# A change to a kernel

A Trainium2 kernel in Tile for eight cores. Each change is traced through the code before it is run; then its result is given, and at the end why.

## The reference

~~~python
import math
import jax, jax.numpy as jnp
from jax import lax
import numpy as np
D_MODEL = 1024
BATCH = 1
SEQ = 1024
DEPTH = 1
SSM_GROUP = 16
SSM_WIDTH = D_MODEL // 2
SSM_GROUPS = SSM_WIDTH // SSM_GROUP
SSM_STATE = 64
CONV_WIDTH = D_MODEL
CONV_K = 3
D_FF = 4 * D_MODEL
NORM_EPS = 1e-6
DT_MIN = 1e-3
DT_MAX = 1e-1
SPLIT_SIZES = (SSM_WIDTH, CONV_WIDTH, CONV_WIDTH, CONV_WIDTH, D_MODEL, D_MODEL)
IN_COLS = sum(SPLIT_SIZES)
SPLIT_POINTS = tuple(int(v) for v in np.cumsum(SPLIT_SIZES)[:-1])
kernel_name = "hybrid_s5_shortconv_gated_block"
def rmsnorm(x, g):
    xf = x.astype(jnp.float32)
    var = jnp.mean(xf * xf, axis=-1, keepdims=True)
    return (xf * lax.rsqrt(var + NORM_EPS) * g.astype(jnp.float32)).astype(x.dtype)
def _ssm_combine(e1, e2):
    a1r, a1i, b1r, b1i = e1
    a2r, a2i, b2r, b2i = e2
    ar = a1r * a2r - a1i * a2i
    ai = a1r * a2i + a1i * a2r
    br = a2r * b1r - a2i * b1i + b2r
    bi = a2r * b1i + a2i * b1r + b2i
    return (ar, ai, br, bi)
def s5_branch(u, lam_re, lam_im, log_dt, b_re, b_im, c_re, c_im, d_skip):
    f32 = jnp.float32
    bsz, seq, _ = u.shape
    uf = u.astype(f32).reshape(bsz, seq, SSM_GROUPS, SSM_GROUP)
    lr = lam_re.astype(f32)
    li = lam_im.astype(f32)
    dt = jnp.exp(log_dt.astype(f32))[:, None]
    mag = jnp.exp(lr * dt)
    ab_re = mag * jnp.cos(li * dt)
    ab_im = mag * jnp.sin(li * dt)
    er = ab_re - 1.0
    ei = ab_im
    den = lr * lr + li * li
    q_re = (er * lr + ei * li) / den
    q_im = (ei * lr - er * li) / den
    br = b_re.astype(f32)
    bi = b_im.astype(f32)
    bb_re = q_re[..., None] * br - q_im[..., None] * bi
    bb_im = q_re[..., None] * bi + q_im[..., None] * br
    bu_re = jnp.einsum('gnc,bsgc->bsgn', bb_re, uf)
    bu_im = jnp.einsum('gnc,bsgc->bsgn', bb_im, uf)
    a_re = jnp.broadcast_to(ab_re[None, None], (1, seq, SSM_GROUPS, SSM_STATE))
    a_im = jnp.broadcast_to(ab_im[None, None], (1, seq, SSM_GROUPS, SSM_STATE))
    _, _, s_re, s_im = lax.associative_scan(_ssm_combine, (a_re, a_im, bu_re, bu_im), axis=1)
    y = (jnp.einsum('gcn,bsgn->bsgc', c_re.astype(f32), s_re)
         - jnp.einsum('gcn,bsgn->bsgc', c_im.astype(f32), s_im))
    y = y + d_skip.astype(f32).reshape(SSM_GROUPS, SSM_GROUP) * uf
    return y.reshape(bsz, seq, SSM_WIDTH)
def causal_short_conv(v, w, b):
    seq = v.shape[1]
    vp = jnp.pad(v, ((0, 0), (CONV_K - 1, 0), (0, 0)))
    out = b
    for k in range(CONV_K):
        out = out + w[k] * vp[:, k:k + seq]
    return out
def mixer_block(xn, w_in, b_in, lam_re, lam_im, log_dt, b_re, b_im, c_re, c_im, d_skip,
                w_glu_a, w_glu_b, conv_w, conv_b, w_conv_out, w_out):
    proj = jnp.einsum('bsd,de->bse', xn, w_in) + b_in
    u_ssm, c_bgate, c_cgate, c_val, g_ssm, g_conv = jnp.split(proj, SPLIT_POINTS, axis=-1)
    y_ssm = s5_branch(u_ssm, lam_re, lam_im, log_dt, b_re, b_im, c_re, c_im, d_skip).astype(xn.dtype)
    z = jax.nn.gelu(y_ssm)
    y_a = jnp.einsum('bse,ed->bsd', z, w_glu_a) * jax.nn.sigmoid(jnp.einsum('bse,ed->bsd', z, w_glu_b))
    y_b = jnp.einsum('bse,ed->bsd', c_bgate * causal_short_conv(c_cgate * c_val, conv_w, conv_b), w_conv_out)
    merged = jax.nn.sigmoid(g_ssm) * y_a + jax.nn.sigmoid(g_conv) * y_b
    return jnp.einsum('bsd,de->bse', merged, w_out)
def squared_relu_mlp(xn, w_ff1, w_ff2):
    h = jax.nn.relu(jnp.einsum('bsd,df->bsf', xn, w_ff1))
    return jnp.einsum('bsf,fd->bsd', h * h, w_ff2)
def setup_float32(seed: int = 0) -> dict:
    key = jax.random.key(0)
    ks = jax.random.split(key, 24)
    L, D, G, N, C = DEPTH, D_MODEL, SSM_GROUPS, SSM_STATE, SSM_GROUP
    nrm = jax.random.normal
    x = nrm(ks[0], (BATCH, SEQ, D), jnp.float32)
    norm_mix_g = 1.0 + 0.02 * nrm(ks[1], (L, D), jnp.float32)
    w_in = nrm(ks[2], (L, D, IN_COLS), jnp.float32) * D ** -0.5
    b_in = 0.02 * nrm(ks[3], (L, IN_COLS), jnp.float32)
    n_idx = jnp.arange(N, dtype=jnp.float32)
    lam_re = -0.5 + 0.01 * nrm(ks[4], (L, G, N), jnp.float32)
    lam_im = math.pi * n_idx[None, None, :] + 0.01 * nrm(ks[5], (L, G, N), jnp.float32)
    log_dt = jax.random.uniform(ks[6], (L, G), jnp.float32, math.log(DT_MIN), math.log(DT_MAX))
    ssm_b_re = nrm(ks[7], (L, G, N, C), jnp.float32) * (2.0 * C) ** -0.5
    ssm_b_im = nrm(ks[8], (L, G, N, C), jnp.float32) * (2.0 * C) ** -0.5
    ssm_c_re = nrm(ks[9], (L, G, C, N), jnp.float32) * (2.0 * N) ** -0.5
    ssm_c_im = nrm(ks[10], (L, G, C, N), jnp.float32) * (2.0 * N) ** -0.5
    ssm_d = 1.0 + 0.1 * nrm(ks[11], (L, SSM_WIDTH), jnp.float32)
    w_glu_a = nrm(ks[12], (L, SSM_WIDTH, D), jnp.float32) * SSM_WIDTH ** -0.5
    w_glu_b = nrm(ks[13], (L, SSM_WIDTH, D), jnp.float32) * SSM_WIDTH ** -0.5
    conv_w = nrm(ks[14], (L, CONV_K, CONV_WIDTH), jnp.float32) * CONV_K ** -0.5
    conv_b = 0.02 * nrm(ks[15], (L, CONV_WIDTH), jnp.float32)
    w_conv_out = nrm(ks[16], (L, CONV_WIDTH, D), jnp.float32) * CONV_WIDTH ** -0.5
    w_out = nrm(ks[17], (L, D, D), jnp.float32) * D ** -0.5
    norm_mlp_g = 1.0 + 0.02 * nrm(ks[18], (L, D), jnp.float32)
    w_ff1 = nrm(ks[19], (L, D, D_FF), jnp.float32) * D ** -0.5
    w_ff2 = nrm(ks[20], (L, D_FF, D), jnp.float32) * D_FF ** -0.5
    norm_final_g = 1.0 + 0.02 * nrm(ks[21], (D,), jnp.float32)
    return {"x": x, "norm_mix_g": norm_mix_g, "w_in": w_in, "b_in": b_in,
            "lam_re": lam_re, "lam_im": lam_im, "log_dt": log_dt,
            "ssm_b_re": ssm_b_re, "ssm_b_im": ssm_b_im, "ssm_c_re": ssm_c_re, "ssm_c_im": ssm_c_im,
            "ssm_d": ssm_d, "w_glu_a": w_glu_a, "w_glu_b": w_glu_b,
            "conv_w": conv_w, "conv_b": conv_b, "w_conv_out": w_conv_out, "w_out": w_out,
            "norm_mlp_g": norm_mlp_g, "w_ff1": w_ff1, "w_ff2": w_ff2, "norm_final_g": norm_final_g}
def reference_float32(x, norm_mix_g, w_in, b_in, lam_re, lam_im, log_dt, ssm_b_re, ssm_b_im, ssm_c_re, ssm_c_im,
              ssm_d, w_glu_a, w_glu_b, conv_w, conv_b, w_conv_out, w_out, norm_mlp_g, w_ff1, w_ff2,
              norm_final_g):
    h = x
    for l in range(DEPTH):
        xn = rmsnorm(h, norm_mix_g[l])
        h = h + mixer_block(xn, w_in[l], b_in[l], lam_re[l], lam_im[l], log_dt[l],
                            ssm_b_re[l], ssm_b_im[l], ssm_c_re[l], ssm_c_im[l], ssm_d[l],
                            w_glu_a[l], w_glu_b[l], conv_w[l], conv_b[l], w_conv_out[l], w_out[l])
        xn = rmsnorm(h, norm_mlp_g[l])
        h = h + squared_relu_mlp(xn, w_ff1[l], w_ff2[l])
    return rmsnorm(h, norm_final_g)
_drawn_inputs = setup_float32
def setup_float32(seed=0):
    import zlib
    import numpy as np
    out = dict(_drawn_inputs(seed))
    spreads = {}
    factors = {'norm_mix_g': 2.848,
     'b_in': 3.038,
     'lam_re': 64.0,
     'lam_im': 36.264,
     'log_dt': 37.088,
     'ssm_b_re': 51.328,
     'ssm_b_im': 50.624,
     'ssm_c_re': 50.64,
     'ssm_c_im': 50.968,
     'conv_b': 21.055,
     'norm_mlp_g': 12.02,
     'norm_final_g': 7.613,
     'ssm_d': 8.0}
    for name, (base, spread) in spreads.items():
        noise = np.random.default_rng([zlib.crc32(name.encode()), seed]).standard_normal(out[name].shape)
        drawn = base * np.exp(spread * noise) if base else spread * noise
        out[name] = __import__('jax').numpy.asarray(drawn.astype(out[name].dtype))
    for name, factor in factors.items():
        out[name] = (out[name] * factor).astype(out[name].dtype)
    return out
def setup_inputs():
    return {k: jnp.asarray(v).astype(jnp.bfloat16) for k, v in setup_float32(0).items()}
def reference(**inputs):
    out = reference_float32(**{k: v.astype(jnp.float32) for k, v in inputs.items()})
    return jax.tree.map(lambda v: v.astype(jnp.bfloat16), out)
~~~

## The kernel

This version passes the check below. Parts that the changes do not touch are left out, as marked.

~~~python
import contextlib
import concourse.bass as bass
import concourse.tile as tile
from concourse import mybir
from concourse.libnrt import (
    PhysicalAddress,
    get_dma_mask_from_physical,
    logical_to_physical_core_id,
)
from concourse.masks import make_identity
BF = mybir.dt.bfloat16
F32 = mybir.dt.float32
AF = mybir.ActivationFunctionType
OP = mybir.AluOpType
POOL = mybir.EngineType.Pool
ORDERED = {mybir.EngineType.SP, mybir.EngineType.PE, mybir.EngineType.Activation, mybir.EngineType.DVE, POOL}
EPS = 1e-6
MAGIC = 12582912.0
TWO_PI = 6.283185307179586
KEEP = {
    "x_own", "cols", "g_fin", "w_ga", "w_gb", "w_co", "w_o", "w_f1", "x_tl", "pairs", "z_mine", "z_all",
    "c_mine", "c_all", "g_mine", "g_all", "xg", "ident", "sqrt_eps", "colt",
}
def input_shard_spec():
    every = ("core_a", "core_b", "hbm")
    return {
        "lam_re": (None, every, None),
        "lam_im": (None, every, None),
        "log_dt": (None, every),
        "ssm_b_re": (None, every, None, None),
        "ssm_b_im": (None, every, None, None),
        "ssm_c_re": (None, every, None, None),
        "ssm_c_im": (None, every, None, None),
        "ssm_d": (None, every),
        "conv_w": (None, None, every),
        "conv_b": (None, every),
        "w_ff1": (None, None, "hbm"),
        "w_ff2": (None, "hbm", None),
    }
def _peer(arm, rank):
    lg = arm.logical - arm.logical % 8 + rank
    phys = logical_to_physical_core_id(lg, arm.node_id_4, trn_type="TRN2")
    pa = PhysicalAddress.from_phys(phys)
    return pa, get_dma_mask_from_physical(arm.pa.phys, phys)
def kernel(tc: tile.TileContext, ins: dict, outs: list) -> None:
    nc = tc.nc
    out = outs[0]
    v, s, g, te, sy = nc.vector, nc.scalar, nc.gpsimd, nc.tensor, nc.sync
    pid = sy.partition_id()
    pid_g = g.partition_id()
    with (
        tc.tile_pool(name="sb", bufs=1) as sb,
        tc.tile_pool(name="ps", bufs=1, space=bass.MemoryType.PSUM) as pp,
        contextlib.ExitStack() as early_stack,
    ):
        early = early_stack.enter_context(tc.tile_pool(name="early", bufs=1))
        def T(name, shape, dt=BF):
            return (sb if name in KEEP else early).tile(shape, dt, name=name)
        def PS(tag, shape, dt, bufs):
            return pp.tile(shape, dt, name=tag, tag=tag, bufs=bufs)
# ... lines 61 to 63 left out
        w_in = T("w_in", [128, 8, 704])
        rows = T("rows", [16, 128])
        rowt = T("rowt", [22, 128])
        ldt = T("ldt", [128, 4])
        cnat = T("cnat", [64, 2, 2, 64])
        ynat = T("ynat", [128, 2, 4, 16])
# ... lines 70 to 75 left out
        w_o = T("w_o", [128, 8, 1024])
        w_f1 = T("w_f1", [128, 8, 2048])
        z_mine = T("z_mine", [128, 4, 128])
        z_all = T("z_all", [128, 4, 128])
        c_mine = T("c_mine", [128, 8, 128])
        c_all = T("c_all", [128, 8, 128])
        g_mine = T("g_mine", [128, 2, 8, 128])
        g_all = T("g_all", [128, 8, 2, 128])
        cols = T("cols", [128, 16], F32)
        colt = T("colt", [128, 22], F32)
        g_mix = lambda k: cols[:, k : k + 1]
        lam_re, lam_im = cols[:, 8:12], cols[:, 12:16]
        tcol = lambda i: colt[:, i : i + 1]
        xT_own = [T("xT_own%d" % i, [128, 2, 128]) for i in range(4)]
        xT = [T("xT%d" % i, [128, 8, 2, 128]) for i in range(4)]
        xg = T("xg", [128, 8, 128])
        diag = T("diag", [128, 128])
        ssq = T("ssq", [128, 2], F32)
        rstd = T("rstd", [128, 1], F32)
        warm = T("warm", [128, 512])
        ident = T("ident", [128, 128])
# ... lines 97 to 99 left out
        sqrt_eps = T("sqrt_eps", [128, 1], F32)
        V0, V1, V2, V3, V4, V5, V6, V7, NK = 0, 9, 18, 26, 34, 42, 50, 51, 52
        kv = T("kv", [128, NK], F32)
# ... lines 103 to 114 left out
        def load_lam(e, i, nm):
            e.dma_start(
                out=rows[8 + 4 * i : 12 + 4 * i, :].rearrange("g (h n) -> g h n", h=2),
                in_=ins[nm][0].unsqueeze(1).to_broadcast([4, 2, 64]),
            )
        load_lam(s, 0, "lam_re")
        load_lam(s, 1, "lam_im")
        s.dma_start(out=rows[0:8, :], in_=ins["norm_mix_g"][0].rearrange("(k p) -> k p", p=128))
        s.dma_start(out=ldt[:], in_=ins["log_dt"][0].partition_broadcast(128))
        sy.dma_start(out=x_own[:], in_=xsrc[:, bass.ds(pid, 1), :])
        def load_w(i, base):
            sy.dma_start(
                out=w_in[:, :, 64 + 128 * i : 192 + 128 * i],
                in_=wsrc[:, :, bass.ds(pid * 128 + base, 128)],
            )
        sy.dma_start(out=w_in[:, :, 0:64], in_=wsrc[:, :, bass.ds(pid * 64, 64)])
        load_w(1, 1536)
        sy.dma_start(out=rowt[0:8, :], in_=ins["norm_mlp_g"][0].rearrange("(k p) -> k p", p=128))
        sy.dma_start(out=rowt[13:16, :], in_=ins["conv_w"][0])
        sy.dma_start(out=rowt[16:17, :], in_=ins["conv_b"][:, :])
        for i, cn in enumerate(("ssm_c_re", "ssm_c_im")):
            sy.dma_start(
                out=cnat[:, i, :, :],
                in_=ins[cn][0].rearrange("g c n -> (g c) n").unsqueeze(1).to_broadcast([64, 2, 64]),
            )
        for i, bn in enumerate(("ssm_b_re", "ssm_b_im")):
            for h in range(2):
                sy.dma_start(out=ynat[64 * h : 64 * h + 64, i, :, :], in_=ins[bn][0].rearrange("g n c -> n g c"))
        def load_rowt():
            g.dma_start(
                out=rowt[17:21, :].rearrange("g (t a) -> g t a", t=8),
                in_=ins["ssm_d"][0].rearrange("(g a) -> g a", a=16).unsqueeze(1).to_broadcast([4, 8, 16]),
            )
            g.dma_start(
                out=rowt[11:13, :],
                in_=ins["b_in"][0, 3584:5632].rearrange("(r i p) -> i r p", i=2, p=128)[:, bass.ds(pid_g, 1), :],
            )
            g.dma_start(
                out=rowt[21:22, :].rearrange("o (h n) -> o h n", h=2),
                in_=ins["b_in"][0:1, bass.ds(pid_g * 64, 64)].unsqueeze(1).to_broadcast([1, 2, 64]),
            )
            g.dma_start(
                out=rowt[8:11, :],
                in_=ins["b_in"][0, 512:3584].rearrange("(i r p) -> i r p", i=3, p=128)[:, bass.ds(pid_g, 1), :],
            )
        def load_tail():
            for n in range(4):
                a = slice(256 * n, 256 * n + 256)
                g.dma_start(
                    out=x_tl[32 * n : 32 * n + 32, :, :],
                    in_=xsrc[:, bass.ds(pid_g, 1), a].rearrange("(b q) o d -> q b (o d)", b=4),
                )
                g.dma_start(out=g_fin[32 * n : 32 * n + 32, :], in_=ins["norm_final_g"][a].partition_broadcast(32))
        def touch(t):
            g.memset(t, 0.0)
        def load_late_w_in():
            touch(w_in[0:1, 0, 320:321])
            load_w(2, 2560)
            load_w(0, 512)
            sy.dma_start(out=w_in[:, :, 448:704], in_=wsrc[:, :, bass.ds(pid * 256 + 3584, 256)])
        def load_glu():
            for dst, name in ((w_gb, "w_glu_b"), (w_ga, "w_glu_a")):
                src = ins[name][0].rearrange("(r g a) d -> g r a d", r=8, g=4)
                for gi in range(4):
                    sy.dma_start(out=dst[:, gi, :], in_=src[gi])
        def load_k8(dst, name, gate):
            src = ins[name][0].rearrange("(k p) d -> p k d", p=128)
            for k in range(8):
                if gate:
                    touch(dst[0:1, k, 0:1])
                sy.dma_start(out=dst[:, k, :], in_=src[:, k, :])
        f1src = ins["w_ff1"][0].rearrange("(k p) f -> p k f", p=128)
        def load_f1(n, gate):
            for i in range(n[0], n[1]):
                h, k = divmod(i, 8)
                a = slice(1024 * h, 1024 * h + 1024)
                if gate:
                    g.memset(w_f1[0:1, k, a.start : a.start + 1], 0.0)
                sy.dma_start(out=w_f1[:, k, a], in_=f1src[:, k, a])
        def xTh(half, k):
            return xT[k % 4][:, 4 * half : 4 * half + 4, k // 4, :]
        def project(half, col):
            ps = PS("mm", [128, 512], F32, 5)
            for k in range(8):
                te.matmul(ps[:], w_in[:, k, col : col + 128], xTh(half, k), start=k == 0, stop=k == 7)
            return ps
        p4 = lambda ps: ps[:].rearrange("p (t c) -> p t c", t=4)
        def gate(ps, half, i):
            s.activation(g_mine[:, i, 4 * half : 4 * half + 4, :], p4(ps), AF.Sigmoid, bias=tcol(11 + i))
        cg = T("cg", [128, 8, 128])
        cb_ = T("cbg", [128, 8, 128])
        halves = [slice(0, 4), slice(4, 8)]
        def conv_gate(half, ps):
            s.activation(cg[:, halves[half], :], p4(ps), AF.Identity, bias=tcol(9))
        def conv_value(half, ps):
            v.scalar_tensor_tensor(out=vbuf[:, 2 + 4 * half : 6 + 4 * half, :], in0=p4(ps), scalar=tcol(10), in1=cg[:, halves[half], :], op0=OP.add, op1=OP.mult)
        def conv_out_gate(half):
            ps = project(half, 64)
            s.activation(cb_[:, halves[half], :], p4(ps), AF.Identity, bias=tcol(8))
        dt_t, lrdt, theta, turns = small("dt_t"), small("lrdt"), small("theta"), small("turns")
        f1, f8, f8r, rho = small("f1"), small("f8"), small("f8r"), small("rho")
        den, dn2 = small("den"), small("dn2")
        cyc = T("cyc", [128, 4, NK], F32)
        cyr = T("cyr", [128, 4, NK], F32)
        ex = T("ex", [128, 4, NK], F32)
# ... lines 220 to 233 left out
        C3 = TWO_PI - C1 - C2
        pair_of = lambda t: t.unsqueeze(2).to_broadcast([128, 4, 2])
        per_col = lambda t: t[:].unsqueeze(2).to_broadcast([128, 4, NK])
        per_group = lambda t: t[:].unsqueeze(1).to_broadcast([128, 4, NK])
        def ts(o, i, a, op0, b=None, op1=None):
            if op1 is None:
                v.tensor_scalar(out=o, in0=i, scalar1=a, scalar2=None, op0=op0)
            else:
                v.tensor_scalar(out=o, in0=i, scalar1=a, scalar2=b, op0=op0, op1=op1)
        def reduce_angle(c):
            v.scalar_tensor_tensor(out=theta[:], in0=turns[:], scalar=-c, in1=theta[:], op0=OP.mult, op1=OP.add)
        def rot_fraction(i):
            v.scalar_tensor_tensor(out=rot[:, i], in0=rot[:, i], scalar=-MAGIC, in1=base[:], op0=OP.add, op1=OP.subtract)
        def rot_sine(i):
            s.activation(rot[:, i], rot[:, i], AF.Sin, scale=-W2PI, bias=rb[:, i : i + 1])
        def cmul(e, out_t, n, x1, x2, v1, v2, tag):
            t1 = early.tile([128, 4, n, 16], F32, name=tag + "1", tag=tag + "1", bufs=1)
            t2 = early.tile([128, 4, n, 16], F32, name=tag + "2", tag=tag + "2", bufs=1)
            for tt, xx, vi in ((t1, x1, v1), (t2, x2, v2)):
                a = xx.unsqueeze(2).to_broadcast([128, 4, n, 16])
                b = pwr[:, :, vi : vi + n].unsqueeze(3).to_broadcast([128, 4, n, 16])
                e.tensor_tensor(out=tt[:], in0=a, in1=b, op=OP.mult)
            e.tensor_tensor(out=fl(out_t), in0=fl(t1), in1=fl(t2), op=OP.add)
        def warm_up(n):
            for _ in range(n):
                te.matmul(psw_[:], warm[:, 0:128], warm[:], start=True, stop=True)
        with tc.collective(
            replica_groups=[list(range(8))],
            shared_outs=[t[:] for t in xT] + [z_all[:], c_all[:], g_all[:]],
            sems=7,
        ) as cc:
            s_x = cc.sems[0:4]
            s_z, s_c, s_g = cc.sems[4:7]
            v.memset(warm[:], 0.0)
            v.memset(pw_exp[:], -0.5)
            make_identity(nc, ident[:])
            iota = lambda o, pat, base: g.iota(o, pattern=pat, base=base, channel_multiplier=0, allow_small_or_imprecise_dtypes=True)
            iota(kv[:, 0:18].rearrange("p (a b) -> p a b", a=2), [[0, 2], [1, 9]], 0)
            iota(kv[:, 18:34].rearrange("p (a b) -> p a b", a=2), [[0, 2], [1, 8]], 1)
            iota(kv[:, 34:50].rearrange("p (a b) -> p a b", a=2), [[0, 2], [-1, 8]], 7)
            iota(cidx[:], [[1, 128]], 0)
            v.memset(kv[:, 50:52], 1.0)
            phases = [(0.25, 0.5), (0.5, 0.75), (0.5, 0.25), (0.75, 0.5), (0.25, 0.0), (0.5, 0.25), (0.25, 0.25), (0.0, 0.0)]
            edges = [V0, V1, V2, V3, V4, V5, V6, V7, NK]
            for i, (a, b) in enumerate(phases):
                v.memset(ph[0:64, edges[i] : edges[i + 1]], a)
                v.memset(ph[64:128, edges[i] : edges[i + 1]], b)
# ... lines 281 to 299 left out
            xo = x_own[:, 0, :]
            s.activation(cg[:, 0:4].rearrange("p t c -> p (t c)"), xo[:, 512:1024], AF.Square, scale=1.0 / 32, accum_out=ssq[:, 1:2])
            v.scalar_tensor_tensor(
                out=cb_[:, 0:4].rearrange("p t c -> p (t c)"),
                in0=xo[:, 0:512],
                scalar=1.0 / 1024,
                in1=xo[:, 0:512],
                op0=OP.mult,
                op1=OP.mult,
                accum_out=ssq[:, 0:1],
            )
            s.activation(dt_t[:], ldt[:], AF.Exp)
            v.scalar_tensor_tensor(out=rstd[:], in0=ssq[:, 0:1], scalar=EPS, in1=ssq[:, 1:2], op0=OP.add, op1=OP.add)
            g.tensor_tensor(out=rstd[:], in0=rstd[:], in1=pw_exp[:, 0:1], op=OP.pow)
            v.tensor_tensor(out=theta[:], in0=lam_im, in1=dt_t[:], op=OP.mult)
            v.tensor_tensor(out=lrdt[:], in0=lam_re, in1=dt_t[:], op=OP.mult)
            pxg = [PS("mm", [128, 4, 128], BF, 5) for _ in range(2)]
            for k in range(8):
                te.transpose(pxg[k // 4][:, k % 4, :], xo[:, 128 * k : 128 * k + 128], ident[:])
            warm_up(2)
            ts(turns[:], theta[:], 1.0 / TWO_PI, OP.mult, MAGIC, OP.add)
            ts(turns[:], turns[:], -MAGIC, OP.add)
            reduce_angle(C1)
            reduce_angle(C2)
            v.tensor_scalar(out=diag[:], in0=ident[:], scalar1=rstd[:, 0:1], scalar2=None, op0=OP.mult)
            pf = [PS("tp", [128, 4, 128], F32, 3) for _ in range(2)]
            for k in range(8):
                te.matmul(pf[k // 4][:, k % 4, :], xo[:, 128 * k : 128 * k + 128], diag[:], start=True, stop=True)
            for i in range(4):
                v.tensor_scalar(out=xT_own[i][:, 0, :], in0=pf[0][:, i, :], scalar1=g_mix(i), scalar2=None, op0=OP.mult)
                s.activation(xT_own[i][:, 1, :], pf[1][:, i, :], AF.Copy, scale=g_mix(4 + i))
                inc = cc.remote_dma_broadcast_einops(xT[i][:], xT_own[i][:], remote_sem=s_x[i], repeat="R p k c -> S p R k c")
                cc.wait_inc(s_x[i], inc, acquire=[xT[i][:]])
            load_late_w_in()
            load_glu()
            load_k8(w_co, "w_conv_out", False)
            pcs = [PS("tp", [128, 64], BF, 3) for _ in range(2)]
            for i in range(2):
                te.transpose(pcs[i][:], cnat[:, i].rearrange("p h n -> p (h n)"), ident[0:64, 0:64])
            warm_up(5)
            pst = PS("tp", [128, 22], BF, 3)
            te.transpose(pst[:], rowt[:], ident[0:22, 0:22])
            warm_up(2)
            reduce_angle(C3)
            s.activation(rho[:], lrdt[:], AF.Exp, scale=8.0)
            v.tensor_tensor(out=ex[:], in0=per_col(lrdt), in1=per_group(kv), op=OP.mult)
            s.activation(ex[:], ex[:], AF.Exp)
            ts(f1[:], theta[:], 1.0 / TWO_PI, OP.mult, -0.5, OP.max)
            ts(f1[:], f1[:], 0.5, OP.min, 8.0, OP.mult)
            ts(f8r[:], f1[:], MAGIC, OP.add)
            ts(f8r[:], f8r[:], -MAGIC, OP.add)
            v.tensor_sub(f8[:], f1[:], f8r[:])
            ts(f1[:], f1[:], 0.125, OP.mult)
            g.tensor_tensor(
                out=base[:],
                in0=f8[:].unsqueeze(2).to_broadcast([128, 4, 128]),
                in1=cidx[:].unsqueeze(1).to_broadcast([128, 4, 128]),
                op=OP.mult,
            )
            v.tensor_tensor(out=cyc[:], in0=per_col(f1), in1=per_group(kv), op=OP.mult)
            v.tensor_tensor(out=cyc[:], in0=cyc[:], in1=per_group(ph), op=OP.add)
            ts(cyr[:], cyc[:], MAGIC, OP.add)
            v.scalar_tensor_tensor(out=cyc[:], in0=cyr[:], scalar=-MAGIC, in1=cyc[:], op0=OP.add, op1=OP.subtract)
            for i in range(2):
                s.activation(xc[:, i].rearrange("p g c -> p (g c)"), pcs[i][:], AF.Copy)
            s.activation(cyc[:], cyc[:], AF.Sin, scale=-6.2831845)
            v.tensor_copy(colt[:], pst[:])
            for k in range(8):
                s.activation(xg[:, k, :], pxg[k // 4][:, k % 4, :], AF.Copy, scale=tcol(k))
            v.tensor_tensor(out=den[:], in0=lam_re, in1=lam_re, op=OP.mult)
            v.tensor_tensor(out=dn2[:], in0=lam_im, in1=lam_im, op=OP.mult)
            v.tensor_tensor(out=den[:], in0=den[:], in1=dn2[:], op=OP.add)
            v.reciprocal(den[:], den[:])
            v.tensor_tensor(out=pwr[:], in0=cyc[:], in1=ex[:], op=OP.mult)
            ts(pwr[:, :, V6 : V6 + 1], pwr[:, :, V6 : V6 + 1], -1.0, OP.add)
            cmul(g, ca, 9, xc[:, 0], xc[:, 1], V0, V1, "ca")
            v.tensor_tensor(out=er[:], in0=pwr[:, :, V6 : V6 + 2], in1=pair_of(den[:]), op=OP.mult)
            v.tensor_tensor(out=q[:], in0=er[:], in1=pair_of(lam_re), op=OP.mult)
            v.tensor_tensor(out=q2[:], in0=er[:], in1=pair_of(lam_im), op=OP.mult)
            v.tensor_tensor(out=q[:, :, 0], in0=q[:, :, 0], in1=q2[:, :, 1], op=OP.add)
            v.tensor_tensor(out=q[:, :, 1], in0=q[:, :, 1], in1=q2[:, :, 0], op=OP.subtract)
            ts(rot[:, 0], base[:], ph2[:, 0:1], OP.add, MAGIC, OP.add)
            rot_fraction(0)
            rot_sine(0)
            qb = lambda i: q[:, :, i].unsqueeze(1).unsqueeze(3).to_broadcast([128, 2, 4, 16])
            v.tensor_tensor(out=bb[:], in0=ynat[:], in1=qb(0), op=OP.mult)
            v.tensor_tensor(out=bt[:], in0=ynat[:], in1=qb(1), op=OP.mult)
            ts(rot[:, 1], base[:], ph2[:, 1:2], OP.add, MAGIC, OP.add)
            v.tensor_tensor(out=bb[:, 0], in0=bb[:, 0], in1=bt[:, 1], op=OP.subtract)
            v.tensor_tensor(out=bb[:, 1], in0=bb[:, 1], in1=bt[:, 0], op=OP.add)
            rot_fraction(1)
            rot_sine(1)
            s.activation(preload[:], pw_exp[:, 0:1], AF.Gelu_apprx_tanh)
            g.tensor_copy(zwin[0:64, :, 112:128], bb[0:64, 0])
            g.tensor_copy(zwin[64:128, :, 112:128], bb[64:128, 1])
            cmul(v, wn, 8, bb[:, 0], bb[:, 1], V4, V5, "wn")
            for gi in range(4):
                ts(skip[:, gi, :], ident[:], tcol(17 + gi), OP.mult)
            psu = PS("mm", [128, 512], F32, 5)
            pcg = [PS("mm", [128, 512], F32, 5) for _ in range(2)]
            for k in (0, 4, 1, 5, 2, 6, 3, 7):
                for h in range(2):
                    te.matmul(
                        psu[64 * h : 64 * h + 64, :],
                        w_in[:, k, 0:64],
                        xTh(h, k),
                        start=k == 0,
                        stop=k == 7,
                        tile_position=(0, 64 * h),
                    )
                for h in range(2):
                    te.matmul(pcg[h][:], w_in[:, k, 192:320], xTh(h, k), start=k == 0, stop=k == 7)
            u_ct = early.tile([128, 4, 128], BF, name="u_ct", tag="u_p1", bufs=1)
            s.activation(u_ct[:], p4(psu), AF.Identity, bias=tcol(21))
            pcv = PS("mm", [128, 512], F32, 5)
            def value(k0, k1):
                for k in range(k0, k1):
                    te.matmul(pcv[:], w_in[:, k, 320:448], xTh(0, k), start=k == 0, stop=k == 7)
            wT = T("wT", [128, 4, 128])
            wTs = T("wTs", [128, 4, 128])
            ptw = PS("tp", [128, 4, 128], BF, 3)
            for gi in range(4):
                te.transpose(ptw[:, gi, :], wn[:, gi].rearrange("p t a -> p (t a)"), ident[:])
            value(0, 2)
            s.activation(wT[:], ptw[:], AF.Copy)
# ... lines 425 to 434 left out
            def direct(gi):
                te.matmul(psd[:, gi, :], ident[:], skip[:, gi, :], start=True, stop=False)
                for t in range(8):
                    te.matmul(
                        psd[:, gi, 16 * t : 128],
                        zwin[:, gi, 112 - 16 * t : 240 - 16 * t],
                        ca[:, gi, 0 : 8 - t, :].rearrange("p k a -> p (k a)"),
                        start=False,
                        stop=t == 7,
                    )
# ... lines 445 to 476 left out
            p1 = early.tile([128, 4, 128], BF, name="p1", tag="u_p1", bufs=1)
# ... lines 478 to 488 left out
            inc = cc.remote_dma_broadcast_einops(z_all[:], z_mine[:], remote_sem=s_z, rearrange="R (S a) g c -> S (R a) g c")
            load_k8(w_o, "w_out", True)
            cc.wait_inc(s_z, inc, acquire=[z_all[:]])
            v.tensor_copy(vbuf[:, 0:2, 1:128], vbuf[:, 8:10, 0:127])
            o1 = T("o1", [128, 8, 128], F32)
            o2 = T("o2", [128, 8, 128], F32)
            ts(o1[:], vbuf[:, 0:8, :], tcol(13), OP.mult, tcol(16), OP.add)
            v.scalar_tensor_tensor(out=o2[:], in0=vbuf[:, 1:9, :], scalar=tcol(14), in1=o1[:], op0=OP.mult, op1=OP.add)
            conv_out_gate(1)
            v.scalar_tensor_tensor(out=o1[:], in0=vbuf[:, 2:10, :], scalar=tcol(15), in1=o2[:], op0=OP.mult, op1=OP.add)
            v.tensor_tensor(out=c_mine[:], in0=o1[:], in1=cb_[:], op=OP.mult)
            inc = cc.remote_dma_broadcast_einops(c_all[:], c_mine[:], remote_sem=s_c, rearrange="R p S c -> S p R c")
            load_f1((0, 4), True)
            cc.wait_inc(s_c, inc, acquire=[c_all[:]])
            for half in range(2):
                for i in range(2):
                    gate(project(half, 448 + 128 * i), half, i)
            inc = cc.remote_dma_broadcast_einops(g_all[:], g_mine[:], remote_sem=s_g, rearrange="R p i S c -> S p R i c")
            load_f1((4, 16), True)
            cc.wait_inc(s_g, inc, acquire=[g_all[:]])
        early_stack.close()
        early = early_stack.enter_context(tc.tile_pool(name="late", bufs=1, reuse_waits="tile"))
        w_f2 = T("w_f2", [128, 16, 1024])
        src = ins["w_ff2"][0].rearrange("(k p) d -> p k d", p=128)
        for k in range(16):
            sy.dma_start(out=w_f2[:, k, :], in_=src[:, k, :])
        order.close()
        preload2 = T("preload2", [128, 1], F32)
# ... lines 517 to 522 left out
        with tc.collective(
            replica_groups=[list(range(8))],
            shared_outs=[hg_p[:], part_p[:]] + [rank0[:, b, 1:8] for b in range(4)],
            sems=7,
        ) as cc:
            s_h, s_p, s_f = cc.sems[0], cc.sems[1:3], cc.sems[3:7]
            stack = contextlib.ExitStack()
            stack.enter_context(tc.manual_schedule(engines=ORDERED - {POOL}))
            m_t = T("m_t", [128, 8, 128])
            ya = T("ya", [128, 8, 128], F32)
            gall = g_all[:].rearrange("p r i c -> p (r i) c")
            for b in range(2):
                psa = PS("mm", [128, 4, 128], F32, 5)
                psb = PS("mm", [128, 4, 128], F32, 5)
                for ps, w in ((psb, w_gb), (psa, w_ga)):
                    for j in range(4):
                        c0 = 512 * b + 128 * j
                        for k in range(4):
                            te.matmul(ps[:, j, :], w[:, k, c0 : c0 + 128], z_all[:, k, :], start=k == 0, stop=k == 3)
                sg = T("sg%d" % b, [128, 4, 128])
                s.activation(f3(sg[:]), f3(psb[:]), AF.Sigmoid)
                a = slice(4 * b, 4 * b + 4)
                v.tensor_tensor(out=sg[:], in0=sg[:], in1=gall[:, a, :], op=OP.mult)
                v.tensor_tensor(out=ya[:, a, :], in0=sg[:], in1=psa[:], op=OP.mult)
            s.activation(preload2[:], sg[:, 0, 0:1], AF.Sqrt)
            for b in range(2):
                psc = PS("mm", [128, 4, 128], F32, 5)
                for j in range(4):
                    c0 = 512 * b + 128 * j
                    for k in range(8):
                        te.matmul(psc[:, j, :], w_co[:, k, c0 : c0 + 128], c_all[:, k, :], start=k == 0, stop=k == 7)
                a = slice(4 * b, 4 * b + 4)
                yb = early.tile([128, 4, 128], F32, name="yb", tag="yb", bufs=1)
                v.tensor_tensor(out=yb[:], in0=psc[:], in1=gall[:, 8 + 4 * b : 12 + 4 * b, :], op=OP.mult)
                v.tensor_tensor(out=m_t[:, a, :], in0=yb[:], in1=ya[:, a, :], op=OP.add)
            mo = T("mo", [128, 8, 128])
            psos = [PS("mm", [128, 4, 128], F32, 5) for _ in range(2)]
            for kh in range(2):
                for b in range(2):
                    for j in range(4):
                        c0 = 512 * b + 128 * j
                        for k in range(4 * kh, 4 * kh + 4):
                            te.matmul(psos[b][:, j, :], w_o[:, k, c0 : c0 + 128], m_t[:, k, :], start=k == 0 and j == 0, stop=k == 7 and j == 3)
            for b in range(2):
                pso = psos[b]
# ... lines 568 to 571 left out
            for arm in tc.SwitchCoreId([POOL], n=256):
                pa, mask = _peer(arm, (arm.logical % 8) ^ 1)
                cc.remote_dma(hg_p[:], hg[:], remote_sem=s_h, pid=pa.pnc, routing_id=pa.rid, dma_engine_mask=mask)
                cc.wait_inc(s_h, mask.bit_count(), acquire=[hg_p[:]])
            h = T("h", [128, 4, 256], F32)
            sq = T("sqh", [128, 256])
# ... lines 578 to 580 left out
            def residual():
                for b in range(4):
                    for j in range(2):
                        for n in range(4):
                            te.transpose(pth[32 * n : 32 * n + 32, b, j, :], mo[:, 2 * n + j, 32 * b : 32 * b + 32], ident[:], tile_position=(0, 32 * n))
                for b in range(2):
                    a = slice(2 * b, 2 * b + 2)
                    v.tensor_tensor(out=f3(h[:, a]), in0=pth[:, a].rearrange("p a b c -> p (a b c)"), in1=f3(x_tl[:, a]), op=OP.add)
                for b in range(4):
                    s.activation(sq[:], h[:, b], AF.Square, accum_out=ssq_h[:, b : b + 1])
            def residual_scale():
                psh = PS("tp", [128, 4], F32, 3)
                te.matmul(psh[:], pairs[:], ssq_h[:], start=True, stop=True)
                v.tensor_scalar(out=inv_h[:], in0=psh[:], scalar1=1.0 / 1024, scalar2=EPS, op0=OP.mult, op1=OP.add)
                v.reciprocal(inv_h[:], inv_h[:])
            f_own = T("f_own", [128, 16, 128])
            f_par = T("f_par", [128, 16, 128])
            for src_t, dst_t, nm in ((hg, f_own, "a"), (hg_p, f_par, "b")):
                for b in range(4):
# ... lines 600 to 606 left out
                    r = early.tile([128, 4, 128], BF, name="relu", tag="relu", bufs=2)
# ... lines 608 to 611 left out
                    if nm == "a" and b == 2:
                        residual_scale()
            def ff2(f_t, b, hook=None):
                ps = PS("mm", [128, 256], F32, 5)
                for k in range(16):
# ... lines 617 to 628 left out
            for b in range(4):
                ps = ff2(f_par, b)
                s.activation(part[:, b, :], ps[:], AF.Copy)
                if b % 2 == 1:
                    a = slice(b - 1, b + 1)
                    for arm in tc.SwitchCoreId([POOL], n=256):
                        pa, mask = _peer(arm, (arm.logical % 8) ^ 1)
                        cc.remote_dma(part_p[:, a], part[:, a], remote_sem=s_p[b // 2], pid=pa.pnc, routing_id=pa.rid, dma_engine_mask=mask)
                        cc.wait_inc(s_p[b // 2], mask.bit_count(), acquire=[part_p[:, a]])
            ssf = T("ssf", [128, 4], F32)
            rf = T("rf", [128, 4], F32)
            def add_partner(b):
                v.scalar_tensor_tensor(out=h[:, b], in0=part_p[:, b], scalar=inv_h[:, b : b + 1], in1=h[:, b], op0=OP.mult, op1=OP.add)
            def add_own(b, ps):
                v.scalar_tensor_tensor(out=h[:, b], in0=ps[:], scalar=inv_h[:, b : b + 1], in1=h[:, b], op0=OP.mult, op1=OP.add)
                s.activation(sq[:], h[:, b], AF.Square, accum_out=ssf[:, b : b + 1])
            def finish(b):
# ... lines 646 to 652 left out
                for arm in tc.SwitchCoreId([POOL], n=256):
                    me = arm.logical % 8
                    if me == 0:
                        total = 0
                        for r in range(1, 8):
                            p = logical_to_physical_core_id(arm.logical + r, arm.node_id_4, trn_type="TRN2")
                            total += get_dma_mask_from_physical(p, arm.pa.phys).bit_count()
                        cc.wait_inc(s_f[b], total, acquire=[rank0[:, b, 1:8]])
                    else:
                        pa, mask = _peer(arm, 0)
# ... lines 663 to 679 left out
~~~

## The check

Each version is built for the chip and then run in the instruction-level simulator with its race detector on. The run must end, and the outputs must be finite and agree with the reference within bounds. A version can fail by a data race, a semaphore race, a deadlock, NaN or inf, wrong values, a read of memory that it has not written, or a refusal by the build. The simulator fills memory that was never written with NaN and refuses most reads of bytes that still belong to an earlier tile. Tile gives a tile its slot at its first write; tiles of one tag take their slots in the order in which the code first writes them, while other ready work may be reordered; a deadlock over slots is found when the kernel is built.

## Change 1, to the kernel above

~~~diff
--- before.py
+++ after.py
@@ -19,7 +19,7 @@
 TWO_PI = 6.283185307179586
 KEEP = {
     "x_own", "cols", "g_fin", "w_ga", "w_gb", "w_co", "w_o", "w_f1", "x_tl", "pairs", "z_mine", "z_all",
-    "c_mine", "c_all", "g_mine", "g_all", "xg", "ident", "sqrt_eps", "colt",
+    "c_mine", "c_all", "g_mine0", "g_mine1", "g_all0", "g_all1", "xg", "ident", "sqrt_eps", "colt",
 }
 def input_shard_spec():
     every = ("core_a", "core_b", "hbm")
@@ -79,8 +79,8 @@
         z_all = T("z_all", [128, 4, 128])
         c_mine = T("c_mine", [128, 8, 128])
         c_all = T("c_all", [128, 8, 128])
-        g_mine = T("g_mine", [128, 2, 8, 128])
-        g_all = T("g_all", [128, 8, 2, 128])
+        g_mine = [T("g_mine%d" % i, [128, 8, 128]) for i in range(2)]
+        g_all = [T("g_all%d" % i, [128, 8, 128]) for i in range(2)]
         cols = T("cols", [128, 16], F32)
         colt = T("colt", [128, 22], F32)
         g_mix = lambda k: cols[:, k : k + 1]
@@ -129,17 +129,18 @@
             )
         sy.dma_start(out=w_in[:, :, 0:64], in_=wsrc[:, :, bass.ds(pid * 64, 64)])
         load_w(1, 1536)
-        sy.dma_start(out=rowt[0:8, :], in_=ins["norm_mlp_g"][0].rearrange("(k p) -> k p", p=128))
-        sy.dma_start(out=rowt[13:16, :], in_=ins["conv_w"][0])
-        sy.dma_start(out=rowt[16:17, :], in_=ins["conv_b"][:, :])
         for i, cn in enumerate(("ssm_c_re", "ssm_c_im")):
             sy.dma_start(
                 out=cnat[:, i, :, :],
                 in_=ins[cn][0].rearrange("g c n -> (g c) n").unsqueeze(1).to_broadcast([64, 2, 64]),
             )
-        for i, bn in enumerate(("ssm_b_re", "ssm_b_im")):
+        def load_b(e, i, bn):
             for h in range(2):
-                sy.dma_start(out=ynat[64 * h : 64 * h + 64, i, :, :], in_=ins[bn][0].rearrange("g n c -> n g c"))
+                e.dma_start(out=ynat[64 * h : 64 * h + 64, i, :, :], in_=ins[bn][0].rearrange("g n c -> n g c"))
+        load_b(sy, 0, "ssm_b_re")
+        sy.dma_start(out=rowt[0:8, :], in_=ins["norm_mlp_g"][0].rearrange("(k p) -> k p", p=128))
+        sy.dma_start(out=rowt[13:16, :], in_=ins["conv_w"][0])
+        sy.dma_start(out=rowt[16:17, :], in_=ins["conv_b"][:, :])
         def load_rowt():
             g.dma_start(
                 out=rowt[17:21, :].rearrange("g (t a) -> g t a", t=8),
@@ -200,7 +201,7 @@
             return ps
         p4 = lambda ps: ps[:].rearrange("p (t c) -> p t c", t=4)
         def gate(ps, half, i):
-            s.activation(g_mine[:, i, 4 * half : 4 * half + 4, :], p4(ps), AF.Sigmoid, bias=tcol(11 + i))
+            s.activation(g_mine[i][:, 4 * half : 4 * half + 4, :], p4(ps), AF.Sigmoid, bias=tcol(11 + i))
         cg = T("cg", [128, 8, 128])
         cb_ = T("cbg", [128, 8, 128])
         halves = [slice(0, 4), slice(4, 8)]
@@ -259,11 +260,11 @@
                 te.matmul(psw_[:], warm[:, 0:128], warm[:], start=True, stop=True)
         with tc.collective(
             replica_groups=[list(range(8))],
-            shared_outs=[t[:] for t in xT] + [z_all[:], c_all[:], g_all[:]],
-            sems=7,
+            shared_outs=[t[:] for t in xT] + [z_all[:], c_all[:], g_all[0][:], g_all[1][:]],
+            sems=8,
         ) as cc:
             s_x = cc.sems[0:4]
-            s_z, s_c, s_g = cc.sems[4:7]
+            s_z, s_c, s_g = cc.sems[4], cc.sems[5], cc.sems[6:8]
             v.memset(warm[:], 0.0)
             v.memset(pw_exp[:], -0.5)
             make_identity(nc, ident[:])
@@ -309,6 +310,7 @@
                 accum_out=ssq[:, 0:1],
             )
             s.activation(dt_t[:], ldt[:], AF.Exp)
+            load_b(s, 1, "ssm_b_im")
             v.scalar_tensor_tensor(out=rstd[:], in0=ssq[:, 0:1], scalar=EPS, in1=ssq[:, 1:2], op0=OP.add, op1=OP.add)
             g.tensor_tensor(out=rstd[:], in0=rstd[:], in1=pw_exp[:, 0:1], op=OP.pow)
             v.tensor_tensor(out=theta[:], in0=lam_im, in1=dt_t[:], op=OP.mult)
@@ -318,10 +320,12 @@
                 te.transpose(pxg[k // 4][:, k % 4, :], xo[:, 128 * k : 128 * k + 128], ident[:])
             warm_up(2)
             ts(turns[:], theta[:], 1.0 / TWO_PI, OP.mult, MAGIC, OP.add)
+            v.tensor_tensor(out=ex[:], in0=per_col(lrdt), in1=per_group(kv), op=OP.mult)
             ts(turns[:], turns[:], -MAGIC, OP.add)
+            v.tensor_scalar(out=diag[:], in0=ident[:], scalar1=rstd[:, 0:1], scalar2=None, op0=OP.mult)
             reduce_angle(C1)
             reduce_angle(C2)
-            v.tensor_scalar(out=diag[:], in0=ident[:], scalar1=rstd[:, 0:1], scalar2=None, op0=OP.mult)
+            reduce_angle(C3)
             pf = [PS("tp", [128, 4, 128], F32, 3) for _ in range(2)]
             for k in range(8):
                 te.matmul(pf[k // 4][:, k % 4, :], xo[:, 128 * k : 128 * k + 128], diag[:], start=True, stop=True)
@@ -333,23 +337,44 @@
             load_late_w_in()
             load_glu()
             load_k8(w_co, "w_conv_out", False)
+            warm_up(5)
             pcs = [PS("tp", [128, 64], BF, 3) for _ in range(2)]
             for i in range(2):
                 te.transpose(pcs[i][:], cnat[:, i].rearrange("p h n -> p (h n)"), ident[0:64, 0:64])
-            warm_up(5)
+            warm_up(2)
+            s.activation(rho[:], lrdt[:], AF.Exp, scale=8.0)
+            s.activation(ex[:], ex[:], AF.Exp)
+            ts(f1[:], theta[:], 1.0 / TWO_PI, OP.mult, -0.5, OP.max)
+            v.tensor_tensor(out=den[:], in0=lam_re, in1=lam_re, op=OP.mult)
+            ts(f1[:], f1[:], 0.5, OP.min, 8.0, OP.mult)
+            v.tensor_tensor(out=dn2[:], in0=lam_im, in1=lam_im, op=OP.mult)
+            ts(f8r[:], f1[:], MAGIC, OP.add)
+            v.tensor_tensor(out=den[:], in0=den[:], in1=dn2[:], op=OP.add)
+            ts(f8r[:], f8r[:], -MAGIC, OP.add)
+            v.reciprocal(den[:], den[:])
+            v.tensor_sub(f8[:], f1[:], f8r[:])
+            ts(f1[:], f1[:], 0.125, OP.mult)
+            psu = PS("mm", [128, 512], F32, 5)
+            pcg = [PS("mm", [128, 512], F32, 5) for _ in range(2)]
+            def first_pass(i):
+                for k in (i, i + 4):
+                    for h in range(2):
+                        te.matmul(
+                            psu[64 * h : 64 * h + 64, :],
+                            w_in[:, k, 0:64],
+                            xTh(h, k),
+                            start=k == 0,
+                            stop=k == 7,
+                            tile_position=(0, 64 * h),
+                        )
+                for k in (i, i + 4):
+                    for h in range(2):
+                        te.matmul(pcg[h][:], w_in[:, k, 192:320], xTh(h, k), start=k == 0, stop=k == 7)
+            first_pass(0)
             pst = PS("tp", [128, 22], BF, 3)
             te.transpose(pst[:], rowt[:], ident[0:22, 0:22])
-            warm_up(2)
-            reduce_angle(C3)
-            s.activation(rho[:], lrdt[:], AF.Exp, scale=8.0)
-            v.tensor_tensor(out=ex[:], in0=per_col(lrdt), in1=per_group(kv), op=OP.mult)
-            s.activation(ex[:], ex[:], AF.Exp)
-            ts(f1[:], theta[:], 1.0 / TWO_PI, OP.mult, -0.5, OP.max)
-            ts(f1[:], f1[:], 0.5, OP.min, 8.0, OP.mult)
-            ts(f8r[:], f1[:], MAGIC, OP.add)
-            ts(f8r[:], f8r[:], -MAGIC, OP.add)
-            v.tensor_sub(f8[:], f1[:], f8r[:])
-            ts(f1[:], f1[:], 0.125, OP.mult)
+            for i in range(1, 4):
+                first_pass(i)
             g.tensor_tensor(
                 out=base[:],
                 in0=f8[:].unsqueeze(2).to_broadcast([128, 4, 128]),
@@ -363,13 +388,6 @@
             for i in range(2):
                 s.activation(xc[:, i].rearrange("p g c -> p (g c)"), pcs[i][:], AF.Copy)
             s.activation(cyc[:], cyc[:], AF.Sin, scale=-6.2831845)
-            v.tensor_copy(colt[:], pst[:])
-            for k in range(8):
-                s.activation(xg[:, k, :], pxg[k // 4][:, k % 4, :], AF.Copy, scale=tcol(k))
-            v.tensor_tensor(out=den[:], in0=lam_re, in1=lam_re, op=OP.mult)
-            v.tensor_tensor(out=dn2[:], in0=lam_im, in1=lam_im, op=OP.mult)
-            v.tensor_tensor(out=den[:], in0=den[:], in1=dn2[:], op=OP.add)
-            v.reciprocal(den[:], den[:])
             v.tensor_tensor(out=pwr[:], in0=cyc[:], in1=ex[:], op=OP.mult)
             ts(pwr[:, :, V6 : V6 + 1], pwr[:, :, V6 : V6 + 1], -1.0, OP.add)
             cmul(g, ca, 9, xc[:, 0], xc[:, 1], V0, V1, "ca")
@@ -378,6 +396,9 @@
             v.tensor_tensor(out=q2[:], in0=er[:], in1=pair_of(lam_im), op=OP.mult)
             v.tensor_tensor(out=q[:, :, 0], in0=q[:, :, 0], in1=q2[:, :, 1], op=OP.add)
             v.tensor_tensor(out=q[:, :, 1], in0=q[:, :, 1], in1=q2[:, :, 0], op=OP.subtract)
+            v.tensor_copy(colt[:], pst[:])
+            for k in range(8):
+                s.activation(xg[:, k, :], pxg[k // 4][:, k % 4, :], AF.Copy, scale=tcol(k))
             ts(rot[:, 0], base[:], ph2[:, 0:1], OP.add, MAGIC, OP.add)
             rot_fraction(0)
             rot_sine(0)
@@ -395,20 +416,6 @@
             cmul(v, wn, 8, bb[:, 0], bb[:, 1], V4, V5, "wn")
             for gi in range(4):
                 ts(skip[:, gi, :], ident[:], tcol(17 + gi), OP.mult)
-            psu = PS("mm", [128, 512], F32, 5)
-            pcg = [PS("mm", [128, 512], F32, 5) for _ in range(2)]
-            for k in (0, 4, 1, 5, 2, 6, 3, 7):
-                for h in range(2):
-                    te.matmul(
-                        psu[64 * h : 64 * h + 64, :],
-                        w_in[:, k, 0:64],
-                        xTh(h, k),
-                        start=k == 0,
-                        stop=k == 7,
-                        tile_position=(0, 64 * h),
-                    )
-                for h in range(2):
-                    te.matmul(pcg[h][:], w_in[:, k, 192:320], xTh(h, k), start=k == 0, stop=k == 7)
             u_ct = early.tile([128, 4, 128], BF, name="u_ct", tag="u_p1", bufs=1)
             s.activation(u_ct[:], p4(psu), AF.Identity, bias=tcol(21))
             pcv = PS("mm", [128, 512], F32, 5)
@@ -498,14 +505,14 @@
             v.scalar_tensor_tensor(out=o1[:], in0=vbuf[:, 2:10, :], scalar=tcol(15), in1=o2[:], op0=OP.mult, op1=OP.add)
             v.tensor_tensor(out=c_mine[:], in0=o1[:], in1=cb_[:], op=OP.mult)
             inc = cc.remote_dma_broadcast_einops(c_all[:], c_mine[:], remote_sem=s_c, rearrange="R p S c -> S p R c")
-            load_f1((0, 4), True)
+            load_f1((0, 3), True)
             cc.wait_inc(s_c, inc, acquire=[c_all[:]])
-            for half in range(2):
-                for i in range(2):
+            for i in range(2):
+                for half in range(2):
                     gate(project(half, 448 + 128 * i), half, i)
-            inc = cc.remote_dma_broadcast_einops(g_all[:], g_mine[:], remote_sem=s_g, rearrange="R p i S c -> S p R i c")
-            load_f1((4, 16), True)
-            cc.wait_inc(s_g, inc, acquire=[g_all[:]])
+                inc = cc.remote_dma_broadcast_einops(g_all[i][:], g_mine[i][:], remote_sem=s_g[i], rearrange="R p S c -> S p R c")
+                load_f1(((3, 5), (5, 16))[i], True)
+                cc.wait_inc(s_g[i], inc, acquire=[g_all[i][:]])
         early_stack.close()
         early = early_stack.enter_context(tc.tile_pool(name="late", bufs=1, reuse_waits="tile"))
         w_f2 = T("w_f2", [128, 16, 1024])
@@ -530,7 +537,6 @@
             stack.enter_context(tc.manual_schedule(engines=ORDERED - {POOL}))
             m_t = T("m_t", [128, 8, 128])
             ya = T("ya", [128, 8, 128], F32)
-            gall = g_all[:].rearrange("p r i c -> p (r i) c")
             for b in range(2):
                 psa = PS("mm", [128, 4, 128], F32, 5)
                 psb = PS("mm", [128, 4, 128], F32, 5)
@@ -542,7 +548,7 @@
                 sg = T("sg%d" % b, [128, 4, 128])
                 s.activation(f3(sg[:]), f3(psb[:]), AF.Sigmoid)
                 a = slice(4 * b, 4 * b + 4)
-                v.tensor_tensor(out=sg[:], in0=sg[:], in1=gall[:, a, :], op=OP.mult)
+                v.tensor_tensor(out=sg[:], in0=sg[:], in1=g_all[0][:, a, :], op=OP.mult)
                 v.tensor_tensor(out=ya[:, a, :], in0=sg[:], in1=psa[:], op=OP.mult)
             s.activation(preload2[:], sg[:, 0, 0:1], AF.Sqrt)
             for b in range(2):
@@ -553,7 +559,7 @@
                         te.matmul(psc[:, j, :], w_co[:, k, c0 : c0 + 128], c_all[:, k, :], start=k == 0, stop=k == 7)
                 a = slice(4 * b, 4 * b + 4)
                 yb = early.tile([128, 4, 128], F32, name="yb", tag="yb", bufs=1)
-                v.tensor_tensor(out=yb[:], in0=psc[:], in1=gall[:, 8 + 4 * b : 12 + 4 * b, :], op=OP.mult)
+                v.tensor_tensor(out=yb[:], in0=psc[:], in1=g_all[1][:, 4 * b : 4 * b + 4, :], op=OP.mult)
                 v.tensor_tensor(out=m_t[:, a, :], in0=yb[:], in1=ya[:, a, :], op=OP.add)
             mo = T("mo", [128, 8, 128])
             psos = [PS("mm", [128, 4, 128], F32, 5) for _ in range(2)]
~~~

### Trace

1. Hunks in the diff's order.
 - `KEEP`: names `g_mine0/1` and `g_all0/1` replace `g_mine` and `g_all`.
 - Tiles: [128, 2, 8, 128] and [128, 8, 2, 128] become two [128, 8, 128] each.
 - Loads: three `rowt` DMAs move after `cnat` and the first `ynat` load; `load_b` is introduced.
 - `gate` writes `g_mine[i][:, 4*half:4*half+4, :]`.
 - Collective: `shared_outs` lists two `g_all` tiles, `sems` 7 to 8, `s_g` is a pair.
 - `load_b(s, 1, "ssm_b_im")` moves to the scalar queue.
 - `ex` product, `diag` and `reduce_angle(C3)` move earlier.
 - `warm_up(5)` precedes `pcs`; the `den`, `f1` and `f8` work moves up; `psu` and `pcg` (tag "mm", 5 slots) are allocated and filled by `first_pass` around `pst` (tag "tp", 3 slots).
 - `colt` and `xg` move below `q`; the old `psu`/`pcg` block goes.
 - Gate loop becomes i outer, half inner, with one broadcast per i; `load_f1` ranges change.
 - `gall` goes; its readers use `g_all[0]` and `g_all[1]`.

2. Moved loads. `ynat[:, 1]` is written by `e.dma_start(out=ynat[64 * h : 64 * h + 64, i, :, :]` with e = `s`, i = 1, h = 0 and 1. The first printed reader is `in0=ynat[:]`, much later on the vector engine. The same tile with the same index is written, before the read in code order, and Tile tracks the dependency through the tile. The scalar queue can issue a DMA; the Trainium skill's DMA page names ACT as a hardware-descriptor issuer for plain copies. The `rowt` rows 0:8, 13:16 and 16:17 remain written before `te.transpose(pst[:], rowt[:], ...)`.

3. Early vector work. `ex` reads `lrdt`, written by the `lrdt[:]` product above it, and `kv`, written by iotas and a memset. `diag` reads `rstd`, finished by the `OP.pow` instruction earlier in the code. `theta` is reduced by C1, C2 and C3 in the same sequence, and `f1` reads it only afterwards. `den` has its squares, sum and reciprocal before `er` reads it. Values are unchanged.

4. PSUM slots. Can `pcg[1]` be stuck? On tag "mm" the printed first writes are `pxg` 2, `psu` 1, `pcg` 2, which is 5 of 5 slots. `pxg` now lives until `xg`, which needs `colt`, which needs `pst`, which PE issues after `first_pass(0)`. The five fit without releasing `pxg`. The allocation of `psw_` is left out: if it sits on "mm", its last printed use is the `warm_up(2)` before `first_pass(0)`, which frees its slot in time for `pcg[1]`. Later uses in the omitted lines cannot be judged.
 On tag "tp" the printed order is `pf` 2, `pcs` 2, `pst`. The `pcs` tiles are freed by the `xc` copies, whose scalar-queue predecessors are `rho` and `ex`, neither dependent on `pst`. No printed cycle exists. `pcv` comes sixth on "mm" and waits for `xg`; by then `pst` has already been issued by PE.

5. `first_pass` by hand: i = 0 gives k = 0, 4; i = 1 gives 1, 5; i = 3 gives 3, 7. `start=k == 0` falls on the first matmul of each half and `stop=k == 7` on the last. The two halves of `psu` write partitions 0:64 and 64:128, so one half's start clears other quadrants than the other's; the Trainium skill's PSUM page gives the cleared zone as the bank times the quadrants written. `pst` lies in another tile. Columns 0:64 and 192:320 of `w_in` were loaded by the opening DMAs. Sums are preserved.

6. Semaphores. `cc.sems[6:8]` yields two entries out of 8; each broadcast i increments `s_g[i]` and is awaited by `cc.wait_inc(s_g[i], inc, acquire=[g_all[i][:]])`. No increment shares a wait. `load_f1` covers 0..2, 3..4 and 5..15: all 16 pieces once.

7. Broadcast shape. `"R p S c -> S p R c"` is the pattern already used for `c_mine` to `c_all`, with equal shapes. Receiver S gets, at `g_all[i][:, R, :]`, sender R's gate projection i for the receiver's token slice. Every one of the 8 R rows is written for both i.

8. Does R index the right gate channel block? Core R's gate weights come from `wsrc[:, :, bass.ds(pid * 256 + 3584, 256)]`, a contiguous 256 columns. Projection i uses `project(half, 448 + 128 * i)`, hence global columns 3584 + 256R + 128i. The bias agrees: `"(r i p) -> i r p"` selects block 2R + i. Neither line is changed by the diff.
 The reference splits 3584:4608 as `g_ssm` (8 blocks of 128, global blocks 0..7) and 4608:5632 as `g_conv` (blocks 8..15). So cores 0..3 hold `g_ssm` and cores 4..7 hold `g_conv`, two adjacent blocks per core.

9. The old read flattened with `"p r i c -> p (r i) c"`, giving index 2R + i, the global block. `gall[:, a, :]` with a = 0..3 and 4..7 was `g_ssm`, and `8 + 4 * b` onward was `g_conv`. That was consistent.

10. The new read `g_all[0][:, a, :]` takes core R = a, i = 0, so block 2a. Output block 0: block 0, right. Block 1: block 2, wrong. Block 4: block 8, which is `g_conv` block 0. Block 7: block 14, `g_conv` block 6.
 For the conv branch, `g_all[1][:, 4 * b : 4 * b + 4, :]` takes block 2m + 1 where 8 + m is wanted. m = 0: block 1, a `g_ssm` block. m = 3: block 7 instead of 11. m = 7: block 15, right.
 Only 2 of 16 blocks are correct. The split would suit a layout in which i means branch and R the block (columns 3584 + 1024i + 128R), but no hunk alters the weight or bias loads to that.

11. Consequence. `sg` and `yb` multiply `y_a` and `y_b` by sigmoids of unrelated projections, in 7 of 8 channel blocks of each branch. The values are written, finite and in (0, 1), so no NaN or unwritten read follows. `m_t`, `mo`, the residual and the MLP then carry the error into every output channel.

12. Ranking: the mismatched gate blocks are certain on every schedule and on every core. The only competing concern is slot pressure on "mm" with the hidden `psw_`, which the printed lines do not turn into a cycle. The forecast is a run that ends with finite outputs that disagree with the reference.

Verdict before the run: it gives wrong values (chance of passing: 4 in 100).

### Result

The version gave wrong values.

~~~text
AssertionError: relative error 8.345704e-01 > 2e-2
assert 0.8345703777440815 < 0.02
~~~

## Trying a fix

Steps 8 to 10 found this fault: blocks 2R + i are read as block R of branch i. The message's 0.8345 against 0.02 is that mismatch. Loading columns 3584 + 1024i + 128R, with matching bias rows, keeps both split broadcasts; reindexing the readers would need both.

~~~diff
--- before.py
+++ after.py
@@ -149,5 +149,5 @@
             g.dma_start(
                 out=rowt[11:13, :],
-                in_=ins["b_in"][0, 3584:5632].rearrange("(r i p) -> i r p", i=2, p=128)[:, bass.ds(pid_g, 1), :],
+                in_=ins["b_in"][0, 3584:5632].rearrange("(i r p) -> i r p", i=2, p=128)[:, bass.ds(pid_g, 1), :],
             )
             g.dma_start(
@@ -173,5 +173,6 @@
             load_w(2, 2560)
             load_w(0, 512)
-            sy.dma_start(out=w_in[:, :, 448:704], in_=wsrc[:, :, bass.ds(pid * 256 + 3584, 256)])
+            load_w(3, 3584)
+            load_w(4, 4608)
         def load_glu():
             for dst, name in ((w_gb, "w_glu_b"), (w_ga, "w_glu_a")):
~~~

`load_w(3, 3584)` and `load_w(4, 4608)` fill columns 448:576 and 576:704, so i selects the branch and R its block, as the readers index. The bias follows the same split. One more DMA reaches `w_in`, with no new tile or semaphore count. The failing run reached the comparison, so a hidden deadlock is unlikely; a second value error remains the small risk. Chance of passing: 94 in 100.

The patched version passed the check.

The pass confirms that branch-first weight columns and bias rows agree with the readers, though the patched version was not run on a chip. Neither hunk was tested alone. The patch cures the fault: the program now loads other gate columns per core. It keeps both split broadcasts and gives up only the single 256-column load, now two DMAs. Reindexing the gate readers to 2R + i is another place to mend.

## Why change 1 failed

The rule comes from the code: the layout a sender writes must be the one the reader indexes, and a gathered tile carries no record of which global block each core computed.

Before the change the old `gall` rearrange `p r i c -> p (r i) c` restored the global block order, so the contiguous columns per core and the readers agreed.

A chip would be harmed too: the wrong index is in the program itself, independent of timing (not run there).

The trace in hindsight. The forecast was right, by the real cause. Step 10 decided it, on the layout set out in steps 8 and 9, and its count of 2 correct blocks in 16 holds on recount.

Step 6 is false in "is awaited by `cc.wait_inc`": that call only declares the count, and the later reads of `g_all[i]` wait for it. The conclusion there is unaffected.

Step 4 partly rested on left-out lines for `psw_`. The run ended with a value comparison, so no slot deadlock or unwritten read stopped it. The patched version keeps those allocations and passed.

To carry over. When a gathered buffer is split into one tile per projection index, recompute which global channel block each (core, index) pair holds from the weight and bias slices, and compare it block by block with what each new reader wants.
